# Score matmuls and softmax preparation of the differential attention: low-part key operands duplicated over both partition halves by DMA, and the slope folded into the reduce

A Trainium2 kernel in Tile, reviewed for correctness before it was run.

## The reference

~~~python
import math
import jax, jax.numpy as jnp
from jax import lax
import numpy as np
D_MODEL = 1024
BATCH = 1
SEQ = 1024
DEPTH = 1
MIX_WIDTH = D_MODEL
DIFF_WIDTH = MIX_WIDTH // 2
RET_WIDTH = MIX_WIDTH - DIFF_WIDTH
N_DIFF_HEADS = 4
DIFF_HEAD_DIM = DIFF_WIDTH // N_DIFF_HEADS // 2
DIFF_V_DIM = 2 * DIFF_HEAD_DIM
N_RET_HEADS = 4
RET_HEAD_DIM = RET_WIDTH // N_RET_HEADS
D_FF = 4 * D_MODEL
Q_BLOCK = 128
RET_CHUNK = 128
NORM_EPS = 1e-5
IN_WIDTH = 3 * DIFF_WIDTH + 4 * RET_WIDTH
kernel_name = "hybrid_diffattn_retention_block"
def rms_norm(x, g, eps=NORM_EPS):
    xf = x.astype(jnp.float32)
    y = xf * lax.rsqrt(jnp.mean(xf * xf, axis=-1, keepdims=True) + eps)
    return (y * g.astype(jnp.float32)).astype(x.dtype)
def alibi_slopes(n_heads):
    return jnp.exp2(-8.0 * jnp.arange(1, n_heads + 1, dtype=jnp.float32) / n_heads)
def diff_attention(q, k, v, lam):
    b, s = q.shape[0], q.shape[1]
    nb = s // Q_BLOCK
    scale = DIFF_HEAD_DIM ** -0.5
    slopes = alibi_slopes(N_DIFF_HEADS)
    kpos = jnp.arange(s, dtype=jnp.float32)
    qb = (q * scale).reshape(b, nb, Q_BLOCK, N_DIFF_HEADS, 2, DIFF_HEAD_DIM)
    qb = qb.transpose(1, 0, 3, 4, 2, 5)
    kt = k.transpose(0, 2, 3, 1, 4)
    vt = v.transpose(0, 2, 1, 3)
    def block(args):
        bi, qblk = args
        qpos = (bi * Q_BLOCK + jnp.arange(Q_BLOCK)).astype(jnp.float32)
        dist = qpos[:, None] - kpos[None, :]
        bias = jnp.where(dist >= 0, -slopes[:, None, None] * dist, -jnp.inf)
        scores = jnp.einsum('bhmqd,bhmkd->bhmqk', qblk, kt) + bias[None, :, None]
        p = jax.nn.softmax(scores, axis=-1)
        a = p[:, :, 0] - lam * p[:, :, 1]
        return jnp.einsum('bhqk,bhkv->bhqv', a, vt)
    out = lax.map(block, (jnp.arange(nb), qb))
    return out.transpose(1, 0, 3, 2, 4).reshape(b, s, N_DIFF_HEADS, DIFF_V_DIM)
def retention_chunkwise(q, k, v):
    b, s = q.shape[0], q.shape[1]
    C = RET_CHUNK
    nc = s // C
    log_g = jnp.log1p(-jnp.exp2(-5.0 - jnp.arange(N_RET_HEADS, dtype=jnp.float32)))
    i = jnp.arange(C, dtype=jnp.float32)
    rel = i[:, None] - i[None, :]
    d_intra = jnp.where(rel >= 0, jnp.exp(log_g[:, None, None] * jnp.maximum(rel, 0.0)), 0.0)
    q_decay = jnp.exp(log_g[:, None] * (i + 1.0))[None, :, :, None]
    k_decay = jnp.exp(log_g[:, None] * (C - 1.0 - i))[None, :, :, None]
    chunk_decay = jnp.exp(log_g * C)[None, :, None, None]
    k = k * (RET_HEAD_DIM ** -0.5)
    def to_chunks(t):
        return t.reshape(b, nc, C, N_RET_HEADS, t.shape[-1]).transpose(1, 0, 3, 2, 4)
    def step(state, inp):
        qc, kc, vc = inp
        intra = jnp.einsum('bhqd,bhkd->bhqk', qc, kc) * d_intra[None]
        o = (jnp.einsum('bhqk,bhkv->bhqv', intra, vc)
             + jnp.einsum('bhqd,bhdv->bhqv', qc, state) * q_decay)
        state = state * chunk_decay + jnp.einsum('bhkd,bhkv->bhdv', kc * k_decay, vc)
        return state, o
    state0 = jnp.zeros((b, N_RET_HEADS, RET_HEAD_DIM, RET_HEAD_DIM), jnp.float32)
    _, o = lax.scan(step, state0, (to_chunks(q), to_chunks(k), to_chunks(v)))
    return o.transpose(1, 0, 3, 2, 4).reshape(b, s, N_RET_HEADS, RET_HEAD_DIM)
def setup_inputs(seed: int = 0) -> dict:
    key = jax.random.key(seed)
    ks = jax.random.split(key, 16)
    f32 = jnp.float32
    def nrm(k, shape, scale):
        return jax.random.normal(k, shape, f32) * scale
    return {
        "x": nrm(ks[0], (BATCH, SEQ, D_MODEL), 1.0),
        "norm1_g": 1.0 + nrm(ks[1], (DEPTH, D_MODEL), 0.02),
        "w_in": nrm(ks[2], (DEPTH, D_MODEL, IN_WIDTH), D_MODEL ** -0.5),
        "lambda_q1": nrm(ks[3], (DEPTH, DIFF_HEAD_DIM), 0.1),
        "lambda_k1": nrm(ks[4], (DEPTH, DIFF_HEAD_DIM), 0.1),
        "lambda_q2": nrm(ks[5], (DEPTH, DIFF_HEAD_DIM), 0.1),
        "lambda_k2": nrm(ks[6], (DEPTH, DIFF_HEAD_DIM), 0.1),
        "diff_norm_g": 1.0 + nrm(ks[7], (DEPTH, DIFF_V_DIM), 0.02),
        "ret_norm_g": 1.0 + nrm(ks[8], (DEPTH, RET_WIDTH), 0.02),
        "w_out": nrm(ks[9], (DEPTH, MIX_WIDTH, D_MODEL), MIX_WIDTH ** -0.5),
        "norm2_g": 1.0 + nrm(ks[10], (DEPTH, D_MODEL), 0.02),
        "w_up": nrm(ks[11], (DEPTH, D_MODEL, D_FF), D_MODEL ** -0.5),
        "w_down": nrm(ks[12], (DEPTH, D_FF, D_MODEL), D_FF ** -0.5),
        "final_norm_g": 1.0 + nrm(ks[13], (D_MODEL,), 0.02),
    }
def reference(x, norm1_g, w_in, lambda_q1, lambda_k1, lambda_q2, lambda_k2,
              diff_norm_g, ret_norm_g, w_out, norm2_g, w_up, w_down, final_norm_g):
    b, s = x.shape[0], x.shape[1]
    f32 = jnp.float32
    splits = [DIFF_WIDTH, 2 * DIFF_WIDTH, 3 * DIFF_WIDTH,
              3 * DIFF_WIDTH + RET_WIDTH, 3 * DIFF_WIDTH + 2 * RET_WIDTH,
              3 * DIFF_WIDTH + 3 * RET_WIDTH]
    for l in range(DEPTH):
        lambda_init = 0.8 - 0.6 * math.exp(-0.3 * l)
        h = rms_norm(x, norm1_g[l])
        proj = jnp.einsum('bsd,de->bse', h, w_in[l]).astype(f32)
        dq, dk, dv, rq, rk, rv, rg = jnp.split(proj, splits, axis=-1)
        lam = (jnp.exp(jnp.sum(lambda_q1[l].astype(f32) * lambda_k1[l].astype(f32)))
               - jnp.exp(jnp.sum(lambda_q2[l].astype(f32) * lambda_k2[l].astype(f32)))
               + lambda_init)
        dq = dq.reshape(b, s, N_DIFF_HEADS, 2, DIFF_HEAD_DIM)
        dk = dk.reshape(b, s, N_DIFF_HEADS, 2, DIFF_HEAD_DIM)
        dv = dv.reshape(b, s, N_DIFF_HEADS, DIFF_V_DIM)
        a_out = diff_attention(dq, dk, dv, lam)
        a_out = rms_norm(a_out, diff_norm_g[l]) * (1.0 - lambda_init)
        a_out = a_out.reshape(b, s, DIFF_WIDTH)
        rq = rq.reshape(b, s, N_RET_HEADS, RET_HEAD_DIM)
        rk = rk.reshape(b, s, N_RET_HEADS, RET_HEAD_DIM)
        rv = rv.reshape(b, s, N_RET_HEADS, RET_HEAD_DIM)
        r_out = retention_chunkwise(rq, rk, rv)
        r_out = rms_norm(r_out, ret_norm_g[l].reshape(N_RET_HEADS, RET_HEAD_DIM))
        r_out = r_out.reshape(b, s, RET_WIDTH) * jax.nn.silu(rg)
        mix = jnp.concatenate([a_out, r_out], axis=-1).astype(x.dtype)
        x = x + jnp.einsum('bse,ed->bsd', mix, w_out[l])
        h2 = rms_norm(x, norm2_g[l])
        up = jnp.square(jax.nn.relu(jnp.einsum('bsd,df->bsf', h2, w_up[l])))
        x = x + jnp.einsum('bsf,fd->bsd', up, w_down[l])
    return rms_norm(x, final_norm_g)
_first_inputs = setup_inputs
def setup_inputs(seed=0):
    import zlib
    import numpy as np
    out = dict(_first_inputs(seed))
    spreads = {}
    factors = {'lambda_q1': 4.024,
     'lambda_k1': 2.917,
     'lambda_q2': 8.0,
     'diff_norm_g': 5.299,
     'ret_norm_g': 7.959,
     'norm2_g': 3.582,
     'final_norm_g': 2.733}
    for name, (base, spread) in spreads.items():
        noise = np.random.default_rng([zlib.crc32(name.encode()), seed]).standard_normal(out[name].shape)
        drawn = base * np.exp(spread * noise) if base else spread * noise
        out[name] = __import__('jax').numpy.asarray(drawn.astype(out[name].dtype))
    for name, factor in factors.items():
        out[name] = (out[name] * factor).astype(out[name].dtype)
    return out
_narrow_inputs = setup_inputs
def setup_inputs(seed=0):
    out = dict(_narrow_inputs(seed))
    wider = {'lambda_q2': 12.0, 'diff_norm_g': 3.99, 'ret_norm_g': 4.05, 'final_norm_g': 3.07}
    for name, times in wider.items():
        mean = out[name].mean()
        out[name] = (mean + times * (out[name] - mean)).astype(out[name].dtype)
    return out
_drawn_inputs = setup_inputs
def setup_inputs(seed=0):
    import zlib
    import numpy as np
    out = dict(_drawn_inputs(seed))
    spreads = {}
    factors = {'lambda_q2': 8.0}
    for name, (base, spread) in spreads.items():
        noise = np.random.default_rng([zlib.crc32(name.encode()), seed]).standard_normal(out[name].shape)
        drawn = base * np.exp(spread * noise) if base else spread * noise
        out[name] = __import__('jax').numpy.asarray(drawn.astype(out[name].dtype))
    for name, factor in factors.items():
        out[name] = (out[name] * factor).astype(out[name].dtype)
    return out
~~~

## The kernel before

This version passed the check below.

~~~python
import math
from contextlib import ExitStack
import numpy as np
import concourse.bass as bass
import concourse.tile as tile
from concourse import mybir
from concourse._compat import with_exitstack
F32 = mybir.dt.float32
F32R = mybir.dt.float32r
AF = mybir.ActivationFunctionType
ALU = mybir.AluOpType
P = 128
S = 1024
D = 1024
NB = S // P
KC = D // P
DFF = 4096
NFU = DFF // P
NH = 4
EPS = 1e-5
LAMBDA_INIT = 0.8 - 0.6 * math.exp(-0.3 * 0)
MASKED = -1.0e30
WARM = 10
SLOTS = {"x": 16, "raw": 5, "pair": 12, "m": 5, "p": 4, "tab": 2}
@with_exitstack
def hybrid_block_kernel(
    ctx: ExitStack,
    tc: tile.TileContext,
    xT: bass.AP,
    x: bass.AP,
    w_in: bass.AP,
    w_out: bass.AP,
    w_up: bass.AP,
    w_down: bass.AP,
    gains: bass.AP,
    gf: bass.AP,
    lam_vecs: bass.AP,
    consts: bass.AP,
    decay: bass.AP,
    out: bass.AP,
):
    nc = tc.nc
    PSUM = bass.MemoryType.PSUM
    const = ctx.enter_context(tc.tile_pool(name="const", bufs=1))
    small = ctx.enter_context(tc.tile_pool(name="small", bufs=3))
    dram = ctx.enter_context(tc.tile_pool(name="dram", bufs=1, space=bass.MemoryType.DRAM))
    wst = ctx.enter_context(tc.tile_pool(name="wst", bufs=1))
    big = ctx.enter_context(tc.tile_pool(name="big", bufs=1))
    psU = ctx.enter_context(tc.tile_pool(name="psU", bufs=2, space=PSUM))
    psS = ctx.enter_context(tc.tile_pool(name="psS", bufs=2, space=PSUM))
    psT = ctx.enter_context(tc.tile_pool(name="psT", bufs=2, space=PSUM))
    def f(t):
        return t.bitcast(F32)
    def slot(tag, name, shape=(P, 1024), dt=F32):
        return big.tile(list(shape), dt, tag=tag, name=name, bufs=SLOTS[tag])
    def tiny(name, n=1):
        return small.tile([P, n], F32, name=name, tag=f"t{n}", bufs=12 if n < 4 else 6)
    def bank(name):
        return psU.tile([P, 512], F32, tag="u", name=name)
    def banks(name):
        return psS.tile([P, S], F32, tag="s", name=name)
    def tbank(name):
        return psT.tile([P, 512], F32, tag="t", name=name)
    def half(i):
        return slice(i * 512, i * 512 + 512)
    def blk(i):
        return slice(i * P, i * P + P)
    def split(hi, lo, src, lo_eng=None):
        nc.scalar.activation(hi, src, AF.Copy)
        (lo_eng or nc.vector).tensor_tensor(lo, src, f(hi), op=ALU.subtract)
    def weight_tiles(name, pool=None):
        raw = None
        if pool is None:
            raw = wst.tile([P, 1024], F32, tag="wraw", name=f"{name}_raw", bufs=2)
            hi = wst.tile([P, 1024], F32R, tag="whi", name=f"{name}_hi", bufs=2)
            lo = wst.tile([P, 1024], F32R, tag="wlo", name=f"{name}_lo", bufs=2)
        else:
            hi, lo = (slot(pool[i], f"{name}_{i}", dt=F32R) for i in range(2))
        return raw, hi, lo
    def weight(src, name, pool=None):
        raw, hi, lo = weight_tiles(name, pool)
        dst = raw if len(src.shape) == 2 else raw.rearrange("p (a b) -> p a b", a=src.shape[1])
        nc.sync.dma_start(dst, src)
        split(hi, lo, raw, nc.gpsimd)
        return hi, lo
    def rsqrt_mean(dst, ssum, n, tmp):
        nc.vector.tensor_scalar(tmp, ssum, 1.0 / n, EPS, op0=ALU.mult, op1=ALU.add)
        nc.gpsimd.tensor_tensor(dst, tmp, nhalf[:, : dst.shape[-1]], op=ALU.pow)
    gains_sb = const.tile([P, 24], F32, name="gains_sb")
    nc.sync.dma_start(gains_sb, gains)
    g1 = gains_sb[:, 0:8]
    dng = const.tile([P, 1], F32, name="dng")
    nc.vector.tensor_scalar(dng, gains_sb[:, 8:9], 1.0 - LAMBDA_INIT, None, op0=ALU.mult)
    rng = gains_sb[:, 9:13]
    g2c = gains_sb[:, 13:21]
    ident = const.tile([P, P], F32, name="ident")
    maskM = const.tile([P, P], F32, name="maskM")
    ones = const.tile([P, P], F32, name="ones")
    nc.gpsimd.memset(ones, 1.0)
    nhalf = const.tile([P, NB], F32, name="nhalf")
    nc.gpsimd.memset(nhalf, -0.5)
    warm = tbank("warm")
    for i in range(WARM):
        nc.tensor.matmul(warm[:, blk(0)], ones, ones, start=True, stop=True)
    xg_hi = [slot("x", f"xg_hi{c}", dt=F32R) for c in range(KC)]
    xg_lo = [slot("x", f"xg_lo{c}", dt=F32R) for c in range(KC)]
    x_raw = [slot("pair", f"xTraw{c}") for c in range(KC)]
    w_units = {u: weight_tiles(f"w_in{u}") for u in (0, 4)}
    w_units[8] = (slot("raw", "w_in8_raw"),) + weight_tiles("w_in8", ("p", "p"))[1:]
    def load_x(c, lo_=0, n=S):
        cs = slice(lo_, lo_ + n)
        raw, hi, lo = x_raw[c][:, cs], xg_hi[c][:, cs], xg_lo[c][:, cs]
        nc.sync.dma_start(raw, xT[blk(c), cs])
        nc.scalar.activation(hi, raw, AF.Copy, scale=g1[:, c : c + 1])
        nc.vector.scalar_tensor_tensor(
            lo, raw, g1[:, c : c + 1], f(hi), op0=ALU.mult, op1=ALU.subtract
        )
    def load_w(u, i):
        ws_ = slice(i * 256, i * 256 + 256)
        raw, hi, lo = (t[:, ws_] for t in w_units[u])
        nc.sync.dma_start(raw, w_in[u, :, ws_])
        split(hi, lo, raw, nc.gpsimd)
    load_w(0, 0)
    load_x(0, 0, 512)
    load_w(4, 0)
    load_x(0, 512, 512)
    load_w(8, 0)
    load_x(1)
    for i in range(1, 4):
        load_w(0, i)
        load_w(4, i)
        load_w(8, i)
        load_x(2 * i)
        load_x(2 * i + 1)
    w_units = {u: w_units[u][1:] for u in w_units}
    nc.sync.dma_start(ident, consts[:, 1152:1280])
    ss1 = const.tile([P, NB], F32, name="ss1")
    rstd1 = const.tile([P, NB], F32, name="rstd1")
    rstdB = slot("tab", "rstdB")
    for b in range(NB):
        xb = slot("pair", f"xb{b}")
        nc.sync.dma_start(xb, x[blk(b), :])
        nc.scalar.activation(xb, xb, AF.Square, accum_out=ss1[:, b : b + 1])
    for hf in range(2):
        ts = slice(hf * 4, hf * 4 + 4)
        rsqrt_mean(rstd1[:, ts], ss1[:, ts], D, tiny("ms", 4))
        diag = slot("pair", f"diag{hf}", (P, 4, P))
        for i in range(4):
            b = hf * 4 + i
            nc.vector.tensor_scalar(diag[:, i, :], ident, rstd1[:, b : b + 1], None, op0=ALU.mult)
        pb = tbank(f"rstdB_ps{hf}")
        nc.tensor.matmul(pb, ones, diag.rearrange("p a b -> p (a b)"), start=True, stop=True)
        nc.scalar.activation(rstdB[:, half(hf)], pb, AF.Copy)
    tabD = slot("tab", "tabD")
    nc.sync.dma_start(tabD, consts[:, 0:1024])
    nc.sync.dma_start(maskM, consts[:, 1024:1152])
    lv = slot("p", "lv", (P, 4, 64))
    nc.sync.dma_start(lv, lam_vecs.partition_broadcast(P))
    ld = const.tile([P, 2], F32, name="ld")
    lj = slot("p", "lj", (P, 64))
    for i in range(2):
        nc.vector.tensor_tensor_reduce(
            lj, lv[:, 2 * i, :], lv[:, 2 * i + 1, :], 1.0, 0.0, ALU.mult, ALU.add, ld[:, i : i + 1]
        )
    le = const.tile([P, 2], F32, name="le")
    nc.scalar.activation(le, ld, AF.Exp)
    neglam = const.tile([P, 1], F32, name="neglam")
    nc.vector.tensor_tensor(neglam, le[:, 1:2], le[:, 0:1], op=ALU.subtract)
    nc.vector.tensor_scalar(neglam, neglam, -LAMBDA_INIT, None, op0=ALU.add)
    def proj_matmuls(ps, w, hf, c):
        whi, wlo = w
        for a, r, first, last in (
            (whi, xg_hi, c == 0, False),
            (whi, xg_lo, False, False),
            (wlo, xg_hi, False, c == KC - 1),
        ):
            nc.tensor.matmul(ps, a[:, blk(c)], r[c][:, half(hf)], start=first, stop=last)
    def evacuate(dst, ps, tab, scale):
        if scale is None:
            nc.vector.tensor_tensor(dst, ps, tab, op=ALU.mult)
        else:
            nc.vector.scalar_tensor_tensor(dst, ps, scale, tab, op0=ALU.mult, op1=ALU.mult)
    def unit(u, dst, key, row=None, scale=None):
        w = weight(w_in[u], f"w_in{u}")
        t = slot("raw", f"proj{u}")
        tab = rstdB
        if row is not None:
            tab = t
            nc.sync.dma_start(t, decay[row : row + 1, :].partition_broadcast(P))
            nc.vector.tensor_tensor(t, t, rstdB, op=ALU.mult)
        for hf in range(2):
            ps = bank(f"pj{u}_{hf}")
            for c in range(KC):
                proj_matmuls(ps, w, hf, c)
                if c % 2 and c < KC - 1:
                    yield
            evacuate(t[:, half(hf)], ps, tab[:, half(hf)], scale)
            if hf == 1:
                dst[key] = t
            yield
    def q_scale(h):
        return 2.0 ** (8.0 * (h + 1) / NH) / 8.0
    raws = [dict() for _ in range(2 * NH)]
    def projections():
        for h in range(1, NH):
            yield from unit(h, raws[h], "q", scale=q_scale(h))
            yield from unit(4 + h, raws[h], "k")
            yield from unit(8 + h, raws[h], "v")
        for h in range(NH):
            d = raws[NH + h]
            yield from unit(16 + h, d, "k", row=4 + h)
            yield from unit(12 + h, d, "q", row=h)
            yield from unit(20 + h, d, "v")
            yield from unit(24 + h, d, "g")
    def pair(src, name):
        hi, lo = slot("pair", f"{name}_hi", dt=F32R), slot("pair", f"{name}_lo", dt=F32R)
        split(hi, lo, src)
        return hi, lo
    def to_tokens(src, hi_of, lo_of, name):
        for g in range(2):
            pt = tbank(f"{name}_tr{g}")
            for i in range(4):
                nc.tensor.transpose(pt[:, blk(i)], src[:, blk(g * 4 + i)], ident)
            p4 = pt.rearrange("p (a b) -> p a b", a=4)
            nc.scalar.activation(hi_of(g), p4, AF.Copy)
            nc.vector.tensor_tensor(lo_of(g), p4, f(hi_of(g)), op=ALU.subtract)
    def values(src, name):
        vs = [slot("pair", f"{name}_{g}", (P, 4, 2, P), F32R) for g in range(2)]
        to_tokens(src, lambda g: vs[g][:, :, 0, :], lambda g: vs[g][:, :, 1, :], name)
        return lambda j: vs[j // 4][:, j % 4, :, :].rearrange("p a b -> p (a b)")
    def attention(h, mix):
        slope = 2.0 ** (-8.0 * (h + 1) / NH)
        d = raws[h]
        lower, upper = slice(0, 64), slice(64, 128)
        qt, kt = d.pop("q"), d.pop("k")
        qs = [slot("pair", f"q{h}_{m}", dt=F32R) for m in range(2)]
        ks = [slot("pair", f"k{h}_{m}", dt=F32R) for m in range(2)]
        klo = slot("pair", f"klo{h}", dt=F32R)
        for m, (own, other) in enumerate(((lower, upper), (upper, lower))):
            nc.scalar.activation(qs[m][own, :], qt[own, :], AF.Copy)
            nc.vector.tensor_tensor(
                qs[m][other, :], qt[own, :], f(qs[m][own, :]), op=ALU.subtract
            )
            nc.scalar.activation(ks[m][own, :], kt[own, :], AF.Copy)
            nc.vector.tensor_copy(ks[m][other, :], f(ks[m][own, :]))
            nc.vector.tensor_tensor(klo[own, :], kt[own, :], f(ks[m][own, :]), op=ALU.subtract)
        v = values(d.pop("v"), f"v{h}")
        o = slot("m", f"ao{h}", (P, NB, P))
        ss = tiny("ass", NB)
        rstd = tiny("arstd", NB)
        def scores(t):
            L = (t + 1) * P
            mx, sm = tiny("mx", 2), tiny("sm", 2)
            pm = []
            pss = [banks(f"sc{h}_{t}_{m}") for m in range(2)]
            for lo_ in range(0, L, 512):
                hs = slice(lo_, min(L, lo_ + 512))
                for m in range(2):
                    nc.tensor.matmul(
                        pss[m][:, hs], qs[m][:, blk(t)], ks[m][:, hs], start=True, stop=False
                    )
                for m, ms in enumerate((lower, upper)):
                    nc.tensor.matmul(
                        pss[m][:, hs], qs[m][ms, blk(t)], klo[ms, hs], start=False, stop=True
                    )
            for m in range(2):
                ps = pss[m]
                sb = slot("p", f"p{h}_{t}_{m}")
                nc.vector.tensor_tensor_reduce(
                    sb[:, :L], ps[:, :L], tabD[:, S - L : S], 1.0, -3.0e38,
                    ALU.add, ALU.max, mx[:, m : m + 1],
                )
                nm = tiny("nm")
                nc.vector.tensor_scalar(nm, mx[:, m : m + 1], -slope, None, op0=ALU.mult)
                nc.scalar.activation(
                    sb[:, :L], sb[:, :L], AF.Exp, bias=nm, scale=slope, accum_out=sm[:, m : m + 1]
                )
                pm.append(sb)
            rs = tiny("rs", 2)
            nc.vector.reciprocal(rs, sm)
            cc = tiny("cc")
            nc.vector.tensor_scalar(
                cc, rs[:, 1:2], sm[:, 0:1], neglam, op0=ALU.mult, op1=ALU.mult
            )
            nc.vector.scalar_tensor_tensor(
                pm[0][:, :L], pm[1][:, :L], cc, pm[0][:, :L], op0=ALU.mult, op1=ALU.add
            )
            return pm[0], rs
        def to_keys(t, A):
            parts = []
            for g0 in range(0, t + 1, 4):
                n = min(4, t + 1 - g0)
                pt = tbank(f"at{h}_{t}_{g0}")
                for i in range(n):
                    nc.tensor.transpose(pt[:, blk(i)], A[:, blk(g0 + i)], ident)
                a2 = slot("pair", f"a{h}_{t}_{g0}", (P, 2, 512), F32R)
                ahi, alo = a2[:, 0, : n * P], a2[:, 1, : n * P]
                nc.scalar.activation(ahi, pt[:, : n * P], AF.Copy)
                nc.vector.tensor_tensor(alo, pt[:, : n * P], f(ahi), op=ALU.subtract)
                parts += [(ahi[:, blk(i)], alo[:, blk(i)]) for i in range(n)]
            return parts
        def weighted(t, parts, rs):
            po = tbank(f"av{h}_{t}")
            for j, (ahi, alo) in enumerate(parts):
                nc.tensor.matmul(po[:, :256], ahi, v(j), start=(j == 0), stop=False)
                nc.tensor.matmul(po[:, :256], alo, v(j), start=False, stop=(j == t))
            o1 = small.tile([P, P], F32, name="o1", tag="o", bufs=2)
            nc.scalar.activation(o1, po[:, P:256], AF.Copy, scale=rs[:, 0:1])
            nc.vector.scalar_tensor_tensor(
                o[:, t, :], po[:, 0:P], rs[:, 0:1], o1, op0=ALU.mult, op1=ALU.add
            )
            oj = small.tile([P, P], F32, name="oj", tag="oj", bufs=1)
            nc.scalar.activation(oj, o[:, t, :], AF.Square, accum_out=ss[:, t : t + 1])
        def finish(g):
            gs = slice(g * 4, g * 4 + 4)
            rsqrt_mean(rstd[:, gs], ss[:, gs], P, tiny("ams", 4))
            pt = tbank(f"amt{h}_{g}")
            for i in range(4):
                t = g * 4 + i
                nc.scalar.activation(o[:, t, :], o[:, t, :], AF.Copy, scale=rstd[:, t : t + 1])
                nc.tensor.transpose(pt[:, blk(i)], o[:, t, :], ident)
            nc.scalar.activation(mix[:, half(g)], pt, AF.Copy, scale=dng)
        yield 3
        ahead = scores(0)
        yield 2
        for n in range(len(late)):
            late.pop(0)()
        for t in range(NB):
            A, rs = ahead
            if t + 1 < NB:
                ahead = scores(t + 1)
            parts = to_keys(t, A)
            yield 1.4
            weighted(t, parts, rs)
            if t == 5:
                finish(0)
            yield 1.2
        late.append(lambda: finish(1))
    def retention(h, mix):
        d = raws[NH + h]
        kt = d.pop("k")
        khi, klo = pair(kt, f"k_r{h}")
        qt = d.pop("q")
        qs = [slot("pair", f"q_r{h}_{g}", (P, 4, 2, P), F32R) for g in range(2)]
        for g in range(2):
            q4 = qt[:, half(g)].rearrange("p (a b) -> p a b", a=4)
            split(qs[g][:, :, 0, :], qs[g][:, :, 1, :], q4)
        kd = [slot("pair", f"kd{h}_{i}", (P, NB, P), F32R) for i in range(2)]
        to_tokens(
            kt,
            lambda g: kd[0][:, g * 4 : g * 4 + 4, :],
            lambda g: kd[1][:, g * 4 : g * 4 + 4, :],
            f"kd{h}",
        )
        yield 1.5
        v = values(d.pop("v"), f"v_r{h}")
        yield 2
        gt = d.pop("g")
        sg = slot("tab", f"sg{h}")
        nc.scalar.activation(sg, gt, AF.Sigmoid)
        nc.vector.tensor_tensor(gt, gt, sg, op=ALU.mult)
        o = slot("m", f"ro{h}", (P, NB, P))
        ss = tiny("rss", NB)
        rstd = tiny("rrstd", NB)
        pst = banks(f"state{h}")
        def steps():
            st = None
            step = 0
            for g in range(2):
                ps = banks(f"rs{h}_{g}")
                for i in range(4):
                    c = g * 4 + i
                    q2 = qs[g][:, i, :, :].rearrange("p a b -> p (a b)")
                    o2 = i * 256
                    nc.tensor.matmul(
                        ps[:, o2 : o2 + 256], khi[:, blk(c)], q2, start=(i % 2 == 0), stop=False,
                        skip_group_check=True,
                    )
                    nc.tensor.matmul(
                        ps[:, o2 : o2 + P], klo[:, blk(c)], q2[:, :P], start=False, stop=True,
                        skip_group_check=True,
                    )
                p4 = ps.rearrange("p (a t b) -> p a t b", a=4, t=2)
                w = slot("tab", f"rw{h}_{g}", (P, 4, P))
                nc.scalar.activation(w, p4[:, :, 1, :], AF.Copy)
                nc.vector.tensor_tensor(w, p4[:, :, 0, :], w, op=ALU.add)
                nc.vector.tensor_tensor(
                    w, w, maskM.unsqueeze(1).to_broadcast([P, 4, P]), op=ALU.mult
                )
                a2 = slot("pair", f"ra{h}_{g}", (P, 2, 512), F32R)
                ahi, alo = a2[:, 0, :], a2[:, 1, :]
                split(ahi, alo, w.rearrange("p a b -> p (a b)"))
                yield step
                step += 1
                for i in range(4):
                    c = g * 4 + i
                    po = tbank(f"rp{h}_{c}")[:, :256]
                    if c:
                        for a in range(2):
                            nc.tensor.matmul(po, qs[g][:, i, a, :], st, start=(a == 0), stop=False)
                    nc.tensor.matmul(po, ahi[:, blk(i)], v(c), start=(c == 0), stop=False)
                    nc.tensor.matmul(po, alo[:, blk(i)], v(c), start=False, stop=True)
                    if c < NB - 1:
                        for a in range(2):
                            nc.tensor.matmul(
                                pst[:, :256], kd[a][:, c, :], v(c),
                                start=(c == 0 and a == 0), stop=(a == 1), skip_group_check=True,
                            )
                        s1 = small.tile([P, P], F32, name="s1", tag="s1", bufs=1)
                        nc.scalar.activation(s1, pst[:, P:256], AF.Copy)
                        nc.vector.tensor_tensor(s1, pst[:, :P], s1, op=ALU.add)
                        st = small.tile([P, 256], F32R, name="st", bufs=2, tag="st")
                        split(st[:, :P], st[:, P:], s1)
                    o1 = small.tile([P, P], F32, name="o1", tag="o", bufs=2)
                    nc.scalar.activation(o1, po[:, P:256], AF.Copy)
                    nc.vector.tensor_tensor(o[:, c, :], po[:, 0:P], o1, op=ALU.add)
                    oj = small.tile([P, P], F32, name="oj", tag="oj", bufs=1)
                    nc.scalar.activation(oj, o[:, c, :], AF.Square, accum_out=ss[:, c : c + 1])
                    yield step
                    step += 1
        def finish(g):
            gs = slice(g * 4, g * 4 + 4)
            rsqrt_mean(rstd[:, gs], ss[:, gs], P, tiny("rms", 4))
            pt2 = tbank(f"rmt{h}_{g}")
            for i in range(4):
                c = g * 4 + i
                nc.scalar.activation(o[:, c, :], o[:, c, :], AF.Copy, scale=rstd[:, c : c + 1])
                nc.tensor.transpose(pt2[:, blk(i)], o[:, c, :], ident)
            nc.vector.scalar_tensor_tensor(
                mix[:, half(g)], pt2, rng[:, h : h + 1], gt[:, half(g)], op0=ALU.mult, op1=ALU.mult
            )
        for step in steps():
            yield 3 if step in (0, 5) else 2.25
            if step == 0:
                for n in range(len(late)):
                    late.pop(0)()
            if step == 6:
                finish(0)
        if h < NH - 1:
            late.append(lambda: finish(1))
        else:
            finish(1)
    mixes = {}
    mix_parts = {}
    x1 = {}
    def out_pass(th, ch):
        two = banks(f"op{th}{ch}")
        ps = [two[:, half(0)], two[:, half(1)], bank(f"op{th}{ch}_2"), bank(f"op{th}{ch}_3")]
        for hd in range(2 * NH):
            if hd % 2 == 0:
                src = w_out[hd * P : hd * P + 256, half(ch)].rearrange("(i p) c -> p i c", p=P)
                whi, wlo = weight(src, f"w_out{th}{ch}{hd}")
            if ch == 0:
                m2 = slot("x", f"mx{hd}_{th}", (P, 2, 512), F32R)
                split(m2[:, 0, :], m2[:, 1, :], mixes[hd][:, half(th)])
                mix_parts[hd, th] = (m2[:, 0, :], m2[:, 1, :])
            mhi, mlo = mix_parts[hd, th]
            ws_ = half(hd % 2)
            for b in range(4):
                for m, r, first, last in (
                    (mhi, whi, hd == 0, False),
                    (mlo, whi, False, False),
                    (mhi, wlo, False, hd == 2 * NH - 1),
                ):
                    nc.tensor.matmul(ps[b], m[:, blk(b)], r[:, ws_], start=first, stop=last)
            yield
        for b in range(4):
            xb = x1[th * 4 + b][:, half(ch)]
            nc.vector.tensor_tensor(xb, ps[b], xb, op=ALU.add)
    ps0 = {}
    for hf in range(2):
        ps0[8, hf] = bank(f"pj8_{hf}")
    for u in (0, 4):
        t = banks(f"pj{u}")
        ps0[u, 0], ps0[u, 1] = t[:, half(0)], t[:, half(1)]
    for c in range(KC):
        for u in (0, 4, 8):
            for hf in range(2):
                proj_matmuls(ps0[u, hf], w_units[u], hf, c)
    for u, key, scale in ((0, "q", q_scale(0)), (4, "k", None), (8, "v", None)):
        t = slot("raw", f"proj{u}")
        for hf in range(2):
            evacuate(t[:, half(hf)], ps0[u, hf], rstdB[:, half(hf)], scale)
        raws[0][key] = t
    filler = projections()
    def fill(n=1):
        for _ in range(n):
            next(filler, None)
    def need(h, keys):
        while not all(k in raws[h] for k in keys):
            next(filler)
    late = []
    owed = 8
    def run(chain, rate=1):
        nonlocal owed
        for eighths in chain:
            owed += eighths * rate
            if owed >= 1:
                fill(int(owed))
                owed -= int(owed)
    for h in range(NH):
        need(h, "qkv")
        mixes[h] = slot("m", f"mix{h}")
        run(attention(h, mixes[h]))
    for h in range(NH):
        need(NH + h, "qkvg")
        mixes[NH + h] = slot("p", f"mix{NH + h}")
        if h == NH - 1:
            fill(100)
            filler = out_pass(0, 0)
            owed = 0.5
            run(retention(h, mixes[NH + h]), 0.25)
        else:
            run(retention(h, mixes[NH + h]))
    for b in range(NB):
        x1[b] = slot("raw" if b < 4 else "pair", f"x1_{b}")
        nc.sync.dma_start(x1[b], x[blk(b), :])
    fill(100)
    ss2 = const.tile([P, 2, NB], F32, name="ss2")
    r2 = const.tile([P, NB], F32, name="r2")
    x1_dram = [dram.tile([P, D], F32, name=f"x1d{b}", tag=f"x1d{b}", bufs=1) for b in range(NB)]
    hf32, hops = {}, {}
    def squares(th, ch):
        for b in range(th * 4, th * 4 + 4):
            junk = slot("tab", f"sq2_{b}_{ch}", (P, 512))
            nc.scalar.activation(
                junk, x1[b][:, half(ch)], AF.Square, accum_out=ss2[:, ch, b : b + 1]
            )
    def h_operand(name, src2, tag):
        hi = slot(tag, f"h{name}_hi", (P, 2, 512), F32R)
        lo = slot(tag, f"h{name}_lo", (P, 2, 512), F32R)
        split(hi, lo, src2)
        return hi, lo
    def second_norm(th):
        ts = slice(th * 4, th * 4 + 4)
        nc.vector.tensor_tensor(ss2[:, 0, ts], ss2[:, 0, ts], ss2[:, 1, ts], op=ALU.add)
        rsqrt_mean(r2[:, ts], ss2[:, 0, ts], D, tiny("n2", 4))
        xn = []
        for b in range(th * 4, th * 4 + 4):
            t = slot("pair", f"xn{b}")
            if th == 0 or b % 2:
                nc.vector.tensor_scalar(t, x1[b], r2[:, b : b + 1], None, op0=ALU.mult)
            else:
                nc.scalar.activation(t, x1[b], AF.Copy, scale=r2[:, b : b + 1])
            nc.sync.dma_start(x1_dram[b], x1[b])
            xn.append(t)
        yield
        for kk in range(2):
            for cp in range(2):
                tag = ("m" if kk == 0 else "p") if th else "tab" if kk and cp else "pair"
                t2 = slot(tag, f"hf{th}{kk}{cp}", (P, 2, 512))
                for i in range(2):
                    c = kk * 4 + cp * 2 + i
                    pt = tbank(f"hT{th}_{c}")
                    for j in range(4):
                        nc.tensor.transpose(pt[:, blk(j)], xn[j][:, blk(c)], ident)
                    nc.scalar.activation(t2[:, i, :], pt, AF.Copy, scale=g2c[:, c : c + 1])
                hf32[kk, th, cp] = t2
                if th == 0 or kk == 1:
                    hops[f"B{kk + 1}{th + 1}", cp] = h_operand(f"B{kk + 1}{th + 1}_{cp}", t2, "x")
                yield
    def h_sum(key):
        for cp in range(2):
            b11, b21 = hf32[0, 0, cp], hf32[1, 0, cp]
            b12, b22 = hf32[0, 1, cp], hf32[1, 1, cp]
            dst, a, b, tag = {
                "T1": (b11, b12, b11, "pair"),
                "T2": (b11, b22, b11, "x"),
                "T3": (b12, b22, b12, "pair"),
                "T4": (b21, b21, b11, "pair"),
            }[key]
            nc.vector.tensor_tensor(dst, a, b, op=ALU.subtract)
            hops[key, cp] = h_operand(f"{key}_{cp}", dst, tag)
    NP = NFU // 2
    U_KEYS = ("A11", "S1", "S2", "S4", "S3", "A12", "A22")
    u_dram = {
        (k, g): dram.tile([P, 2, 512], F32, name=f"ud_{k}_{g}", tag=f"ud_{k}_{g}", bufs=1)
        for k in U_KEYS
        for g in range(NP // 2)
    }
    def w_ops(p):
        ra, rb = (slot("raw", f"wu{2 * p + i}") for i in range(2))
        nc.sync.dma_start(ra, w_up[2 * p])
        nc.sync.dma_start(rb, w_up[2 * p + 1])
        ops = {}
        hi, lo = (wst.tile([P, 1024], F32R, tag=f"w{n}", name=f"aa_{n}{p}", bufs=2) for n in ("hi", "lo"))
        split(hi, lo, ra)
        ops["A11"], ops["A12"] = (hi[:, half(0)], lo[:, half(0)]), (hi[:, half(1)], lo[:, half(1)])
        yield ops
        sb = slot("tab", f"ws{p}")
        tt = nc.vector.tensor_tensor
        s1, s2 = sb[:, half(1)], sb[:, half(0)]
        tt(s1, rb[:, half(0)], rb[:, half(1)], op=ALU.add)
        tt(s2, s1, ra[:, half(0)], op=ALU.subtract)
        hi, lo = (wst.tile([P, 1024], F32R, tag=f"w{n}", name=f"ss_{n}{p}", bufs=2) for n in ("hi", "lo"))
        split(hi, lo, sb)
        ops["S2"], ops["S1"] = (hi[:, half(0)], lo[:, half(0)]), (hi[:, half(1)], lo[:, half(1)])
        yield
        tt(rb[:, half(0)], ra[:, half(0)], rb[:, half(0)], op=ALU.subtract)
        s3 = slot("m", f"s3_{p}", (P, 2, 512), F32R)
        split(s3[:, 0, :], s3[:, 1, :], rb[:, half(0)])
        ops["S3"] = s3[:, 0, :], s3[:, 1, :]
        hi, lo = (wst.tile([P, 1024], F32R, tag="wraw", name=f"as_{n}{p}", bufs=2) for n in ("hi", "lo"))
        split(hi[:, half(0)], lo[:, half(0)], rb[:, half(1)])
        ops["A22"] = hi[:, half(0)], lo[:, half(0)]
        yield
        tt(ra[:, half(1)], ra[:, half(1)], s2, op=ALU.subtract)
        split(hi[:, half(1)], lo[:, half(1)], ra[:, half(1)])
        ops["S4"] = hi[:, half(1)], lo[:, half(1)]
        yield
    def up_product(ps, a, bname, first=True, last=True):
        ahi, alo = a
        for c in range(4):
            bhi, blo = (t[:, c % 2, :] for t in hops[bname, c // 2])
            for l, r, f_, s_ in (
                (ahi, bhi, c == 0, False),
                (ahi, blo, False, False),
                (alo, bhi, False, c == 3),
            ):
                nc.tensor.matmul(
                    ps, l[:, blk(c)], r, start=first and f_, stop=s_, skip_group_check=True
                )
    up_state = {}
    def up_head(p):
        gen = w_ops(p)
        ops = next(gen)
        X = bank(f"upX{p}")
        YW = banks(f"upYW{p}")
        Y, W = YW[:, half(0)], YW[:, half(1)]
        up_product(X, ops["A11"], "B11")
        sc = slot("m" if p == 1 else "raw", f"s{p}", (P, 2, 512))
        nc.scalar.activation(sc[:, 0, :], X, AF.Copy)
        up_product(Y, ops["A12"], "B21")
        ca = slot("p", f"ca{p}")
        nc.vector.tensor_tensor(ca[:, half(0)], Y, sc[:, 0, :], op=ALU.add)
        up_state[p] = gen, ops, X, W, sc, ca
    def up_middle(p):
        gen, ops, X, W, sc, ca = up_state[p]
        next(gen)
        up_product(W, ops["S1"], "T1")
        yield
        up_product(X, ops["S2"], "T2", first=False)
        nc.scalar.activation(sc[:, 1, :], X, AF.Copy)
        yield
        next(gen)
        up_product(X, ops["S3"], "T3", first=False)
        nc.scalar.activation(sc[:, 0, :], X, AF.Copy)
        nc.vector.tensor_tensor(ca[:, half(1)], W, sc[:, 0, :], op=ALU.add)
        next(gen)
        yield
    def store(key, p, src):
        nc.sync.dma_start(u_dram[key, p // 2][:, p % 2, :], src)
    def relu2(t):
        nc.scalar.activation(t, t, AF.Relu)
        nc.scalar.activation(t, t, AF.Square)
    def up_tail(p):
        gen, ops, X, W, sc, ca = up_state.pop(p)
        Z = tbank(f"upZ{p}")
        up_product(Z, ops["A22"], "T4")
        cb = slot("m", f"cb{p}")
        nc.vector.tensor_tensor(cb[:, half(0)], Z, sc[:, 0, :], op=ALU.add)
        up_product(W, ops["S4"], "B22", first=False)
        nc.vector.tensor_tensor(cb[:, half(1)], W, sc[:, 1, :], op=ALU.add)
        relu2(ca)
        store("A11", p, ca[:, half(0)])
        store("A22", p, ca[:, half(1)])
        relu2(cb)
        store("A12", p, cb[:, half(0)])
        tt = nc.vector.tensor_tensor
        a11, a22, a12, a21 = ca[:, half(0)], ca[:, half(1)], cb[:, half(0)], cb[:, half(1)]
        sa = slot("m", f"sa{p}")
        sb = slot("p", f"sb{p}")
        s1, s2, s4 = sa[:, half(0)], sa[:, half(1)], sb[:, half(0)]
        tt(s1, a21, a22, op=ALU.add)
        store("S1", p, s1)
        tt(s2, s1, a11, op=ALU.subtract)
        store("S2", p, s2)
        tt(s4, a12, s2, op=ALU.subtract)
        store("S4", p, s4)
        tt(sb[:, half(1)], a11, a21, op=ALU.subtract)
        store("S3", p, sb[:, half(1)])
    t12 = {}
    n_down = [0]
    def down_right(key, g):
        def load(k, n):
            t = slot("raw", f"dw{key}{g}{k}{n}", (P, 2, 512))
            nc.sync.dma_start(t, w_down[k, n, g].rearrange("p (a b) -> p a b", a=2))
            return t
        sub = ALU.subtract
        tt = nc.vector.tensor_tensor
        if key == "B11":
            return load(0, 0)
        if key == "T1":
            b12, b11 = load(0, 1), load(0, 0)
            t12[g] = t = slot("pair", f"t1_{g}", (P, 2, 512))
            tt(t, b12, b11, op=sub)
            return t
        if key == "T2":
            b22, t = load(1, 1), t12[g]
            tt(t, b22, t, op=sub)
            return t
        if key == "B22":
            return load(1, 1)
        if key == "T3":
            b22, b12 = load(1, 1), load(0, 1)
            tt(b12, b22, b12, op=sub)
            return b12
        if key == "B21":
            return load(1, 0)
        b21 = load(1, 0)
        tt(b21, b21, t12[g], op=sub)
        return b21
    def down_ops(akey, bkey, g):
        tag = ("whi", "wlo", "whi", "wlo", "wraw", "wraw")[n_down[0] % 6]
        n_down[0] += 1
        a = wst.tile([P, 2, 512], F32, tag=tag, name=f"da{akey}{g}", bufs=2)
        nc.sync.dma_start(a, u_dram[akey, g])
        ops = []
        for n, src in (("a", a), ("b", down_right(bkey, g))):
            hi = slot("x", f"d{n}hi{akey}{g}", (P, 2, 512), F32R)
            lo = slot("x", f"d{n}lo{akey}{g}", (P, 2, 512), F32R)
            split(hi, lo, src)
            ops += [hi, lo]
        return ops
    def down_matmuls(ps, ops, b, first, last):
        ahi, alo, bhi, blo = ops
        for j in range(2):
            for l, r, f_, s_ in (
                (ahi, bhi, j == 0, False),
                (ahi, blo, False, False),
                (alo, bhi, False, j == 1),
            ):
                nc.tensor.matmul(
                    ps, l[:, j, blk(b)], r[:, j, :],
                    start=first and f_, stop=last and s_, skip_group_check=True,
                )
    def add_to(b, hf, ps):
        xb = x1[b][:, half(hf)]
        nc.vector.tensor_tensor(xb, ps, xb, op=ALU.add)
    final = {}
    def half_square(b, hf):
        y = final[b][0] if b in final else slot("pair", f"y{b}")
        part = tiny("sf")
        nc.scalar.activation(y[:, half(hf)], x1[b][:, half(hf)], AF.Square, accum_out=part)
        return y, part
    def final_begin(b):
        y, part = half_square(b, 1)
        mean = tiny("mf")
        nc.vector.tensor_scalar(mean, part, 1.0 / D, EPS, op0=ALU.mult, op1=ALU.add)
        xb = x1[b][:, half(1)]
        nc.vector.tensor_tensor(xb, xb, gfB[:, half(1)], op=ALU.mult)
        final[b] = y, mean
    def final_end(b):
        y, part = half_square(b, 0)
        mean, rf = final.pop(b)[1], tiny("rf")
        nc.vector.tensor_scalar(mean, part, 1.0 / D, mean, op0=ALU.mult, op1=ALU.add)
        nc.gpsimd.tensor_tensor(rf, mean, nhalf[:, :1], op=ALU.pow)
        nc.scalar.activation(y[:, half(1)], x1[b][:, half(1)], AF.Copy, scale=rf)
        nc.sync.dma_start(out[blk(b), half(1)], y[:, half(1)])
        nc.vector.scalar_tensor_tensor(
            y[:, half(0)], x1[b][:, half(0)], rf, gfB[:, half(0)], op0=ALU.mult, op1=ALU.mult
        )
        nc.sync.dma_start(out[blk(b), half(0)], y[:, half(0)])
    for _ in out_pass(0, 1):
        pass
    squares(0, 0)
    squares(0, 1)
    filler = second_norm(0)
    for ch in range(2):
        for n, _ in enumerate(out_pass(1, ch)):
            fill(n % 2)
        squares(1, ch)
    fill(100)
    up_head(0)
    up_head(1)
    for _ in second_norm(1):
        pass
    first = [up_middle(p) for p in range(2)]
    for key in ("T1", "T2", "T3"):
        h_sum(key)
        for m in first:
            next(m)
    h_sum("T4")
    up_tail(0)
    up_head(2)
    up_tail(1)
    for p in range(2, NP):
        for _ in up_middle(p):
            pass
        if p + 1 < NP:
            up_head(p + 1)
        up_tail(p)
    plan = (
        ("A11", "B11", "X", True, ((0, 0),)),
        ("S1", "T1", "Y", True, ((1, 1),)),
        ("S2", "T2", "X", False, ((0, 1),)),
        ("S4", "B22", "Y", False, ((0, 1),)),
        ("S3", "T3", "X", False, ((1, 0), (1, 1))),
        ("A12", "B21", "Y", True, ((0, 0),)),
        ("A22", "T4", "X", True, ((1, 0),)),
    )
    NG = NP // 2
    LAST = 4
    gfB = slot("tab", "gfB")
    nc.sync.dma_start(gfB, gf.partition_broadcast(P))
    ps = {}
    for i, (ak, bk, which, fresh, adds) in enumerate(plan):
        if fresh:
            if which == "X":
                t = [banks(f"dX{i}_{n}") for n in range(2)]
                ps[which] = [t[b // 2][:, half(b % 2)] for b in range(4)]
            else:
                ps[which] = [bank(f"dY{i}_0"), bank(f"dY{i}_1"), tbank(f"dY{i}_2"), tbank(f"dY{i}_3")]
        tail = i == len(plan) - 1
        kept = []
        for g in range(NG):
            ops = down_ops(ak, bk, g)
            if tail and g >= NG - LAST:
                kept.append((g, ops))
                continue
            for b in range(4):
                down_matmuls(ps[which][b], ops, b, fresh and g == 0, g == NG - 1)
            if i == 0 and g >= 2:
                for b in (g - 2,) if g < NG - 1 else range(g - 2, NB):
                    x1[b] = slot("m" if b < 5 else "p", f"x1r{b}")
                    nc.sync.dma_start(x1[b], x1_dram[b])
        for b in range(4):
            for g, ops in kept:
                down_matmuls(ps[which][b], ops, b, False, g == NG - 1)
            for th, hf in adds:
                add_to(th * 4 + b, hf, ps[which][b])
            if i == len(plan) - 3:
                final_begin(b)
            elif i == len(plan) - 2:
                final_end(b)
                final_begin(4 + b)
            elif tail:
                final_end(4 + b)
def _constants():
    i = np.arange(P)[:, None]
    c = np.arange(S)[None, :]
    dist = (c - (S - P) - i).astype(np.float64)
    tabD = np.where(dist <= 0, dist, MASKED)
    mask = (np.arange(P)[:, None] <= np.arange(P)[None, :]).astype(np.float64)
    consts = np.concatenate([tabD, mask, np.eye(P)], axis=1).astype(np.float32)
    log_g = np.log1p(-np.exp2(-5.0 - np.arange(NH, dtype=np.float64)))[:, None]
    pos = np.arange(S, dtype=np.float64)[None, :]
    decay = np.concatenate(
        [np.exp(log_g * pos), np.exp(-log_g * pos) * P**-0.5], axis=0
    ).astype(np.float32)
    return consts, decay
def _arrays(inputs):
    a = {k: np.asarray(v) for k, v in inputs.items()}
    x = a["x"][0]
    w_in = a["w_in"][0]
    nu = w_in.shape[1] // P
    def units(w):
        n = w.shape[1] // P
        return w.reshape(KC, P, n, P).transpose(2, 1, 0, 3).reshape(n, P, D)
    gains = np.zeros((P, 24), np.float32)
    gains[:, 0:8] = a["norm1_g"][0].reshape(KC, P).T
    gains[:, 8] = a["diff_norm_g"][0]
    gains[:, 9:13] = a["ret_norm_g"][0].reshape(NH, P).T
    gains[:, 13:21] = a["norm2_g"][0].reshape(KC, P).T
    consts, decay = _constants()
    lam = np.stack([a[f"lambda_{n}"][0] for n in ("q1", "k1", "q2", "k2")])
    arrays = {
        "xT": x.T,
        "x": x,
        "w_in": units(w_in),
        "w_out": a["w_out"][0],
        "w_up": units(a["w_up"][0]),
        "w_down": a["w_down"][0].reshape(NFU // 4, 2, 2, P, 2, 512).transpose(2, 4, 0, 3, 1, 5).reshape(2, 2, NFU // 4, P, 1024),
        "gains": gains,
        "gf": a["final_norm_g"],
        "lam_vecs": lam,
        "consts": consts,
        "decay": decay,
    }
    return {k: np.ascontiguousarray(v) for k, v in arrays.items()}
def kernel(**inputs):
    import concourse.bacc as bacc
    from concourse.bass_utils import run_bass_kernel_spmd
    arrays = _arrays(inputs)
    nc = bacc.Bacc("TRN2", target_bir_lowering=False, num_devices=1)
    args = {
        k: nc.dram_tensor(f"in_{k}", v.shape, mybir.dt.from_np(v.dtype), kind="ExternalInput").ap()
        for k, v in arrays.items()
    }
    out = nc.dram_tensor("out_y", (S, D), F32, kind="ExternalOutput").ap()
    with tile.TileContext(nc) as tc:
        hybrid_block_kernel(tc, **args, out=out)
    r = run_bass_kernel_spmd(nc, [{f"in_{k}": v for k, v in arrays.items()}], core_ids=[0])
    return r.results[0]["out_y"].reshape(1, S, D)
~~~

## The change

The change gives each attention map its own full-height low-part key tile, so every score block becomes two 128-row matmuls per map, `qs·ks` and `qs·kl`, in place of one 128-row and one 64-row matmul. The second partition half of `ks` and `kl` is filled by an SBUF-to-SBUF DMA from the first, which takes the copy off the Vector engine and adds the small `qlo·klo` term. The softmax slope moves into `tensor_tensor_reduce` as a scale of `-slope` with a `min` reduction, so the reduction result is already the bias for `Exp` and one small Vector instruction per map goes away.

~~~diff
--- before.py
+++ after.py
@@ -234,17 +234,18 @@
         lower, upper = slice(0, 64), slice(64, 128)
         qt, kt = d.pop("q"), d.pop("k")
         qs = [slot("pair", f"q{h}_{m}", dt=F32R) for m in range(2)]
         ks = [slot("pair", f"k{h}_{m}", dt=F32R) for m in range(2)]
-        klo = slot("pair", f"klo{h}", dt=F32R)
+        kl = [slot("pair", f"kl{h}_{m}", dt=F32R) for m in range(2)]
         for m, (own, other) in enumerate(((lower, upper), (upper, lower))):
             nc.scalar.activation(qs[m][own, :], qt[own, :], AF.Copy)
             nc.vector.tensor_tensor(
                 qs[m][other, :], qt[own, :], f(qs[m][own, :]), op=ALU.subtract
             )
             nc.scalar.activation(ks[m][own, :], kt[own, :], AF.Copy)
-            nc.vector.tensor_copy(ks[m][other, :], f(ks[m][own, :]))
-            nc.vector.tensor_tensor(klo[own, :], kt[own, :], f(ks[m][own, :]), op=ALU.subtract)
+            nc.sync.dma_start(ks[m][other, :], ks[m][own, :])
+            nc.vector.tensor_tensor(kl[m][own, :], kt[own, :], f(ks[m][own, :]), op=ALU.subtract)
+            nc.sync.dma_start(kl[m][other, :], kl[m][own, :])
         v = values(d.pop("v"), f"v{h}")
         o = slot("m", f"ao{h}", (P, NB, P))
         ss = tiny("ass", NB)
         rstd = tiny("arstd", NB)
@@ -255,26 +256,23 @@
             pss = [banks(f"sc{h}_{t}_{m}") for m in range(2)]
             for lo_ in range(0, L, 512):
                 hs = slice(lo_, min(L, lo_ + 512))
                 for m in range(2):
-                    nc.tensor.matmul(
-                        pss[m][:, hs], qs[m][:, blk(t)], ks[m][:, hs], start=True, stop=False
-                    )
-                for m, ms in enumerate((lower, upper)):
-                    nc.tensor.matmul(
-                        pss[m][:, hs], qs[m][ms, blk(t)], klo[ms, hs], start=False, stop=True
-                    )
+                    for kk, first in ((ks, True), (kl, False)):
+                        nc.tensor.matmul(
+                            pss[m][:, hs], qs[m][:, blk(t)], kk[m][:, hs],
+                            start=first, stop=not first,
+                        )
             for m in range(2):
                 ps = pss[m]
                 sb = slot("p", f"p{h}_{t}_{m}")
                 nc.vector.tensor_tensor_reduce(
-                    sb[:, :L], ps[:, :L], tabD[:, S - L : S], 1.0, -3.0e38,
-                    ALU.add, ALU.max, mx[:, m : m + 1],
+                    sb[:, :L], ps[:, :L], tabD[:, S - L : S], -slope, 3.0e38,
+                    ALU.add, ALU.min, mx[:, m : m + 1],
                 )
-                nm = tiny("nm")
-                nc.vector.tensor_scalar(nm, mx[:, m : m + 1], -slope, None, op0=ALU.mult)
                 nc.scalar.activation(
-                    sb[:, :L], sb[:, :L], AF.Exp, bias=nm, scale=slope, accum_out=sm[:, m : m + 1]
+                    sb[:, :L], sb[:, :L], AF.Exp, bias=mx[:, m : m + 1], scale=-1.0,
+                    accum_out=sm[:, m : m + 1],
                 )
                 pm.append(sb)
             rs = tiny("rs", 2)
             nc.vector.reciprocal(rs, sm)
~~~

## The check

The check is the build for the chip, then a run in the instruction-level simulator with its race detector on. The run must end, and the outputs must be finite and agree with the reference within bounds. The ways it can end:

A. it passes
B. a data race: two accesses to the same memory (SBUF, PSUM or DRAM) that nothing orders, a PSUM bank conflict among them
C. a semaphore race: a wait that different increments can meet, or an increment or clear that is not ordered with a wait and can change what the wait sees
D. deadlock or hang: instructions wait on each other for ever, whether the build finds the cycle, the simulator stops, or the run times out
E. NaN or inf turns up in an output or on the way
F. wrong values: finite, but they differ from the reference by more than the check allows
G. a read of memory that was never written or still holds another tile's data, or an access out of bounds
H. the build refuses the kernel: no space, an operand or instruction that the hardware rules do not allow, or a check of the builder such as low-precision accumulation
I. the chip stops the program with an error

## The review, before the run

**New DMAs: dtype and issuing engine (least trust).** The changed lines are `nc.sync.dma_start(ks[m][other, :], ks[m][own, :])` and the same for `kl[m]`. Both tiles come from `slot("pair", ..., dt=F32R)`, so source and destination are both float32r.

The Trainium skill, page "DMA: Bandwidth & Descriptors", says that a float32r source is read as float32. A float32r destination is therefore always a cast. It also says that a casting DMA may be issued only from GpSimd, and that this split is enforced at build time. These DMAs are issued from `nc.sync`, which is the hardware descriptor path.

No other DMA in the kernel writes a float32r tile. `weight` loads `raw` in F32 and then calls `split`. `load_x` lands in `x_raw`, which is F32. `down_ops` loads an F32 `a`, and `u_dram` is F32. So the passing version gives no evidence that such a DMA is accepted.

The removed line `nc.vector.tensor_copy(ks[m][other, :], f(ks[m][own, :]))` wrote F32R from an engine, where the conversion is legal. The new lines bitcast neither side. With equal bitcasts on both sides there would be no cast, though the F32R operand would then be filled by a plain float32 write. As written, the first `attention(0, ...)` trace should meet the refusal.

**Ordering around the copies.** ACT writes `ks[m][own]`, then DVE and the DMA read it, and the DMA writes `ks[m][other]`. `kl[m][own]` is written by DVE and then copied. The matmuls read all 128 partitions. All of these are accesses to Tile tiles, so the dependencies are tracked. The two halves are disjoint, so a copy does not overlap its own source. Safe.

**Partitions and coverage.** `own`/`other` are 0–63 and 64–127, and both sides are [64, 1024]. Every row of `qs`, `ks` and `kl` is written before use. Safe.

**"pair" slots (12).** Per head there are 2 `qs`, 2 `ks`, 2 `kl` and 2 value tiles, which is 8 where it was 7. `to_keys(t)` adds at most 2 tiles for t ≥ 4, and `weighted(t)` consumes them before the next `to_keys`. The peak need is 10. The deferred `finish(1)` uses no pair tile. Retention is unchanged. No slot cycle was found.

**Sync queue.** The copies wait on ACT or DVE and may delay later weight loads. Those producers do not depend on those later loads, so the cost is time and not a deadlock.

**PSUM.** For each 512-column block and each m, `ks` runs with `start=True, stop=False`, then `kl` with `start=False, stop=True`, over the same columns. Each block lies in one bank. Each accumulation group now closes before the next one opens. All of `[:L]` is written before the reduce reads it. Safe.

**Score algebra.** `qs` holds hi in `own` and lo in `other`. With `ks` duplicated, the first product is `qhi·khi + qlo·khi`. With `kl` duplicated, the second is `qhi·klo + qlo·klo`. This is the full product, slightly more accurate than before.

**Softmax.** If the scale multiplies the sum, `sb = -slope·(ps + tabD)`, and its minimum is `-slope·max`. `Exp` with `scale=-1.0` and `bias=mx` gives `exp(slope·z - slope·max)`, the same as before. Slopes run from 2^-2 to 2^-8, so masked entries become about 2.5e29 down to 3.9e27. These are finite, lie below the 3.0e38 seed, and exponentiate to 0. The old code used scale 1.0 only, so the position of the scale in the instruction is a smaller doubt. If it applied to one input only, values would be wrong.

**Tiny tiles.** Dropping `nm` only lowers pressure on tag `t1`. `mx` lives until both `Exp` calls. Safe.

Chances: A 0.16, B 0.01, C 0.01, D 0.03, E 0.01, F 0.03, G 0.01, H 0.73, I 0.01.

Forecast: H

## The result

The version was refused by the build.

~~~text
ValueError: only gpsimd can initiate dmas that cast (dtypes that differ, or float32r to float32r), but attempted to cast in_=AP(tensor=Tile(name='k0_0_419', shape=VecI64([128, 1024]), dtype=dt.float32r, base_partition=0, manual_sbuf_range=None, manual_base_name=None, donated_from=None), offset=0, ap=[[1024, 64], [1, 1024]], const_val=None, runtime_checks=(), dep_tracking_offset=None) to out=AP(tensor=Tile(name='k0_0_419', shape=VecI64([128, 1024]), dtype=dt.float32r, base_partition=0, manual_sbuf_range=None, manual_base_name=None, donated_from=None), offset=65536, ap=[[1024, 64], [1, 1024]], const_val=None, runtime_checks=(), dep_tracking_offset=None)
  line 890, in kernel: hybrid_block_kernel(tc, **args, out=out)
  line 502, in hybrid_block_kernel: run(attention(h, mixes[h]))
  line 494, in run: for eighths in chain:
  line 245, in attention: nc.sync.dma_start(ks[m][other, :], ks[m][own, :])
~~~

## The repair

A later version passed the same check. Against the failing version:

~~~diff
--- before.py
+++ after.py
@@ -242,9 +242,9 @@
                 qs[m][other, :], qt[own, :], f(qs[m][own, :]), op=ALU.subtract
             )
             nc.scalar.activation(ks[m][own, :], kt[own, :], AF.Copy)
-            nc.sync.dma_start(ks[m][other, :], ks[m][own, :])
+            nc.sync.dma_start(f(ks[m][other, :]), f(ks[m][own, :]))
             nc.vector.tensor_tensor(kl[m][own, :], kt[own, :], f(ks[m][own, :]), op=ALU.subtract)
-            nc.sync.dma_start(kl[m][other, :], kl[m][own, :])
+            nc.sync.dma_start(f(kl[m][other, :]), f(kl[m][own, :]))
         v = values(d.pop("v"), f"v{h}")
         o = slot("m", f"ao{h}", (P, NB, P))
         ss = tiny("ass", NB)
~~~

## Why

The fault is in the two DMAs that the change added to `attention`: `nc.sync.dma_start(ks[m][other, :], ks[m][own, :])` and `nc.sync.dma_start(kl[m][other, :], kl[m][own, :])`. Both ends of each copy are float32r tiles, because `ks` and `kl` come from `slot("pair", ..., dt=F32R)`. Both copies are issued from the sync engine.

The builder counts a copy from float32r to float32r as a cast, and it accepts a casting DMA only from GpSimd. The tool says so: "only gpsimd can initiate dmas that cast (dtypes that differ, or float32r to float32r)". The Trainium skill, page "DMA: Bandwidth & Descriptors", gives the reason: a float32r source is read as float32, so a float32r destination always involves a cast, and casts belong to the software descriptor path. Equal dtypes on the two sides do not help.

The message places the refusal at the first such call. The tile is `k0_0_419`, which is `ks[0]` for h = 0. The input starts at offset 0 and the output at offset 65536. With rows of 1024 elements, 65536 / 1024 = 64, so the copy goes from partitions 0–63 to 64–127. That is the first trip of the m loop, where `own` is `lower` and `other` is `upper`.

The build stopped there, so the `kl` copy was never reached. It has the same form and would be refused by the same rule (not run on its own).

The old line in this place, `nc.vector.tensor_copy(ks[m][other, :], f(ks[m][own, :]))`, was a Vector instruction and did not meet the rule. The other DMAs of the kernel load or store F32 tiles, so the version before never met it either.

The repair changes only the two DMA lines. Each side is wrapped in `f(...)`, which is `t.bitcast(F32)`. Both access patterns are then float32, the dtypes are equal, and no cast remains. The sync engine may then issue the copy.

This cures the fault and does not merely quiet the check. The source half was already written as float32r, `ks` by the `AF.Copy` activation and `kl` by the Vector subtract. The second half needs those same bits, with no new rounding, and a plain copy of 4-byte words delivers them. The repaired version passed the whole check, the comparison with the reference included.

The rest of the change has nothing to do with the refusal. The repair leaves these parts as they were, and they passed with it:

- the two 128-row matmuls per map and column block;
- the extra `kl` tile in the "pair" tag;
- the reduce with `-slope`, `3.0e38` and `ALU.min`;
- the `Exp` with `scale=-1.0` and `bias=mx[:, m : m + 1]`.

By the tool's wording, issuing the unchanged copies from `nc.gpsimd` should also get past this refusal (not run). The evidence does not show whether that would pass the rest of the check. It also does not show whether moving the copy from the Vector engine to DMA made the kernel faster.

## On a chip

The build refuses the kernel, so this version never reaches a chip. The skill page on DMA ties casting to the GpSimd path, which makes the rule more than a checker's preference, but nothing shown tells what a copy of this kind forced onto the sync queue would do there.

## The review in hindsight

The review named the fault and its letter. The deciding step was to read the dtype of both ends from `slot("pair", ..., dt=F32R)` and set it beside the issuing engine. It then applied the rule that a float32r destination always makes a DMA a cast, although the two dtypes are equal.

Checking that no other DMA in the passing version writes a float32r tile mattered as well. It showed that the old kernel's success gave no cover to the new lines. The predicted place, the first trace of `attention(0, ...)`, agrees with the tile and offsets in the message.

The review also noted that equal bitcasts on both sides would remove the cast, which is the repair. It left one reservation, that the F32R operand "would then be filled by a plain float32 write". The passing repair answers it: the builder accepted that write and the values agreed with the reference. The smaller doubt about where the scale acts in the reduce is closed, as far as the simulator goes, by the same run.

## What to carry to other kernels

When a change replaces an engine copy with a DMA, check the dtype of both ends against the engine that issues it. A DMA from float32r to float32r counts as a cast and is refused from the sync engine, even though the dtypes match. If an SBUF-to-SBUF copy's source bytes are already in the form the destination needs, bitcast both sides to float32 so that the DMA is a plain copy. When judging a new DMA, look for an existing one with the same dtypes and issuing engine, since a passing kernel says nothing about a combination it never used.
